# A change to a kernel

A Trainium2 kernel in raw Bass. Each change is traced through the code before it is run; then its result is given, and at the end why.

## The inputs

From the reference program:

~~~python
D_MODEL = 2048
BATCH = 1
SEQ = 256
DEPTH = 2
GRID_W = 64
CTX_LEN = 256
N_MIXERS = 2
N_POOL_LAYERS = (DEPTH + 1) // 2
N_MLA_LAYERS = DEPTH // 2
POOL_WINDOWS = (2, 4, 8, 16)
POOL_GROUPS = len(POOL_WINDOWS)
POOL_GW = D_MODEL // POOL_GROUPS
N_HEADS = 16
Q_LORA = 512
KV_LORA = 512
QK_NOPE = 128
ROPE_DIM = 64
AXIS_DIM = ROPE_DIM // 2
V_DIM = 128
QK_DIM = QK_NOPE + ROPE_DIM
ATTN_SCALE = QK_DIM ** -0.5
ROPE_BASE = 10000.0
Q_BLOCK = 128
D_FF = ((8 * D_MODEL // 3 + 255) // 256) * 256
RMS_EPS = 1e-6
N_MOD = 6
kernel_name = "interleaved_pool_mla_prefix_dit"
_drawn_inputs = setup_inputs
def setup_inputs(seed: int = 0) -> dict:
    key = jax.random.key(seed)
    ks = jax.random.split(key, 18)
    D = D_MODEL
    def nrm(k, shape, scale):
        return jax.random.normal(k, shape, jnp.float32) * scale
    return {
        "x": nrm(ks[0], (BATCH, SEQ, D), 1.0),
        "c": nrm(ks[1], (BATCH, D), 1.0),
        "ctx": nrm(ks[2], (BATCH, CTX_LEN, D), 1.0),
        "c_ctx": nrm(ks[3], (D,), 1.0),
        "ada_w": nrm(ks[4], (DEPTH, D, N_MOD * D), 0.5 * D ** -0.5),
        "ada_b": nrm(ks[5], (DEPTH, N_MOD * D), 0.01),
        "norm_g": 1.0 + nrm(ks[6], (DEPTH, 4, D), 0.05),
        "pool_w": nrm(ks[7], (N_POOL_LAYERS, POOL_GROUPS, POOL_GW, POOL_GW), POOL_GW ** -0.5),
        "pool_scale": 1.0 + nrm(ks[8], (N_POOL_LAYERS, D), 0.1),
        "mla_w_dqkv": nrm(ks[9], (N_MLA_LAYERS, D, Q_LORA + KV_LORA + ROPE_DIM), D ** -0.5),
        "mla_q_norm": 1.0 + nrm(ks[10], (N_MLA_LAYERS, Q_LORA), 0.05),
        "mla_w_uq": nrm(ks[11], (N_MLA_LAYERS, Q_LORA, N_HEADS * QK_DIM), Q_LORA ** -0.5),
        "mla_kv_norm": 1.0 + nrm(ks[12], (N_MLA_LAYERS, KV_LORA), 0.05),
        "mla_w_ukv": nrm(ks[13], (N_MLA_LAYERS, KV_LORA, N_HEADS * (QK_NOPE + V_DIM)), KV_LORA ** -0.5),
        "mla_w_o": nrm(ks[14], (N_MLA_LAYERS, N_HEADS * V_DIM, D), (N_HEADS * V_DIM) ** -0.5),
        "ffn_w1": nrm(ks[15], (DEPTH, D, D_FF), D ** -0.5),
        "ffn_w3": nrm(ks[16], (DEPTH, D, D_FF), D ** -0.5),
        "ffn_w2": nrm(ks[17], (DEPTH, D_FF, D), D_FF ** -0.5),
    }
def setup_inputs(seed=0):
    import zlib
    import numpy as np
    out = dict(_drawn_inputs(seed))
    spreads = {}
    factors = {'mla_q_norm': 8.0, 'mla_kv_norm': 3.955}
    for name, (base, spread) in spreads.items():
        noise = np.random.default_rng([zlib.crc32(name.encode()), seed]).standard_normal(out[name].shape)
        drawn = base * np.exp(spread * noise) if base else spread * noise
        out[name] = __import__('jax').numpy.asarray(drawn.astype(out[name].dtype))
    for name, factor in factors.items():
        out[name] = (out[name] * factor).astype(out[name].dtype)
    return out
~~~

## The kernel

This version passes the check below. Parts that the changes do not touch are left out, as marked.

~~~python
from contextlib import ExitStack
import numpy as np
import concourse.bass as bass
from concourse import mybir
F32 = mybir.dt.float32
F32R = mybir.dt.float32r
ALU = mybir.AluOpType
ACT = mybir.ActivationFunctionType
AX = mybir.AxisListType
P = 128
D = 2048
KT = D // P
SEQ, CTX = 256, 256
TOK = CTX + SEQ
DFF = 5632
# ... lines 16 to 19 left out
LT = LORA // P
# ... lines 21 to 26 left out
RAW_SLOTS = 4
UNIT = 1024
CHUNK = 512
CHUNKS = N_MOD * D // CHUNK
ADA_U = KT * CHUNK // UNIT
FFN_IT = DFF // 256
W_U = KT * 256 // UNIT
W2_U = 2 * D // UNIT
N_TOK = 0
N_ADA0 = N_TOK + 8
N_POOL, M_POOL = N_ADA0 + CHUNKS * ADA_U, 0
N_FFN0, M_FFN0 = N_POOL + 8, M_POOL + 8
ADA_LOOPED = FFN_IT
N_ADA1 = N_FFN0 + FFN_IT * (2 * W_U + W2_U + ADA_U)
N_DQKV, M_DQKV = N_ADA1 + (CHUNKS - ADA_LOOPED) * ADA_U, M_FFN0 + FFN_IT * (2 * W_U + W2_U)
DQKV_U = 4 * 4 + 2
N_HEADS, M_HEADS = N_DQKV + DQKV_U, M_DQKV + DQKV_U
N_WO, M_WO = N_HEADS + 2 * HEADS, M_HEADS + 2 * HEADS
N_FFN1, M_FFN1 = N_WO + 32, M_WO + 32
def program(nc, x, ctx, c, c_ctx, ada_w, ada_b, norm_g, pool_w, pool_scale, w_dqkv, q_norm, w_uq,
            kv_norm, w_ukv, w_o, ffn_w1, ffn_w3, ffn_w2, mats, rope_tables, pool_inv, out):
    stack = ExitStack()
    def sem(name):
        return stack.enter_context(nc.semaphore(name))
# ... lines 51 to 54 left out
    Y_AT, H_AT, U_AT, HC_AT, RAW_AT, SPLIT_AT, MISC_AT = (k * KB for k in (0, 32, 64, 128, 144, 160, 192))
    Y = at("mixer_or_ffn_out", Y_AT, [KT, TOK])
    H = at("stream", H_AT, [KT, TOK])
    U = at("sublayer_in_hilo", U_AT, [2, KT, TOK], F32R)
    HC = at("ffn_hidden_hilo", HC_AT, [2, 2, 2, TOK], F32R)
    RAW = at("raw_units", RAW_AT, [RAW_SLOTS, UNIT])
# ... lines 61 to 68 left out
    COL = misc("scale_gate_cols", [8, 2, KT])
    VEC = misc("param_cols", [P + 2 * 96 + 56])
    SIL = misc("silu_cols", [KT, 32])
    RSTD = misc("rstd", [TOK])
    ACC = misc("square_sum", [TOK])
    SQ = misc("squares", [2, TOK])
    SMALL = misc("softmax_cols", [4, 4])
    ONES = misc("ones", [P])
    assert base + off[0] <= nc.sbuf_usable_end, (off[0], nc.sbuf_usable_end)
    IDENT, SEL, SWAP = MATS[:, 0:P], MATS[:, P:P + 2], MATS[:, P + 2:P + 2 + P]
# ... lines 79 to 82 left out
    TMP = at("norm_tmp", HC_AT, [2, TOK])
# ... lines 84 to 91 left out
    LSQ_KV = at("kv_latent_squares", Y_AT + 18 * KB, [LT, TOK])
# ... lines 93 to 96 left out
    KVL = at("kv_latent_hilo", U_AT, [2, LT, TOK], F32R)
    QL = at("q_latent_hilo", U_AT + 16 * KB, [2, LT, SEQ], F32R)
# ... lines 99 to 101 left out
    V = at("v_hilo", U_AT + 40 * KB, [2, 2, 2, TOK], F32R)
    PT = at("probs_T_hilo", U_AT + 56 * KB, [2, 4, SEQ], F32R)
    KR = at("k_rope_hilo", HC_AT, [2, TOK], F32R)
    PR = at("probs", HC_AT + 4 * KB, [2, 2, TOK])
    QF = at("q_rope_raw", HC_AT + 12 * KB, [SEQ])
    QS = at("q_rope_sin_part", HC_AT + 13 * KB, [SEQ])
    Y1 = at("attn_projected", U_AT + 48 * KB, [KT, SEQ])
    COS, SIN = H[:, 0, 0:SEQ], H[:, 1, 0:SEQ]
    OUTT = at("out_rows", U_AT, [2, D])
    PS = [stack.enter_context(nc.psum_tensor(f"bank{b}", [P, 512], F32)) for b in range(8)]
    raw_full = [sem(f"raw_full{s}") for s in range(RAW_SLOTS)]
    raw_done = [sem(f"raw_done{s}") for s in range(RAW_SLOTS)]
# ... lines 114 to 120 stand in the diff
    col_ready = sem("col_ready")
    out_stored = sem("out_stored")
    def stage_sems(name, *parts):
        return {s: sem(f"{name}_{s}") for s in parts}
    stats = stage_sems("stats", "sq", "acc", "ss", "var", "std", "rstd")
# ... lines 126 to 132 stand in the diff
    norm03, norm10 = norm_stage(3, "t", "h"), norm_stage(4, "t", "hi", "lo")
    norm11, norm12 = norm_stage(5, "t", "h"), norm_stage(6, "t", "hi", "lo")
    norm13 = norm_stage(7, "t", "h")
    pool = {k: sem(f"pool_{k}") for k in ("t", "u", "partial", "s", "m", "d", "hi", "lo", "y")}
    ffn = [{k: sem(f"ffn{l}_{k}") for k in ("silu", "hf", "hi", "lo", "y", "y_free")} for l in range(2)]
    dq = {k: sem(f"dqkv_{k}") for k in ("evac", "sq", "ss", "var", "std", "rstd", "t", "hi", "lo",
                                        "swap", "sin", "cos", "rot", "krhi", "krlo")}
    hd = {k: sem(f"head_{k}") for k in ("qpe", "qn_hi", "qn_lo", "qf", "swap", "sin", "cos", "rot", "qr_hi",
# ... lines 141 to 143 left out
    wo_y = sem("wo_y")
    out_T, out_a, out_b = sem("out_T"), sem("out_a"), sem("out_b")
# ... lines 146 to 148 left out
    def ffn_units(l):
        return 2 * W_U + W2_U + (ADA_U if l == 0 else 0)
    def unit_parts(n, m):
        raw = RAW[:, n % RAW_SLOTS, :]
        slot = m % RAW_SLOTS
        if M_DQKV + 16 <= m < M_DQKV + DQKV_U:
            return [(raw[:, 0:8 * ROPE].rearrange("p (k r) -> p k r", k=8).unsqueeze(2).to_broadcast([P, 8, 2, ROPE]),
                     lambda hl: SPL[:, slot, hl, :].rearrange("p (k h r) -> p k h r", k=8, h=2))]
        if M_HEADS <= m < M_WO and (m - M_HEADS) % 4 < 2:
            cols = raw[:, 0:4 * QK].rearrange("p (k h q) -> p k h q", k=2, h=2)
            def split(hl, lo, hi):
                return SPL[:, slot, hl, 0:4 * QK].rearrange("p (k q) -> p k q", k=2)[:, :, lo:hi].rearrange(
                    "p k (h q) -> p k h q", h=2)
# ... lines 162 to 172 stand in the diff
    def _(sp):
        sp.dma_start(MATS[:, :], mats).then_inc(consts_in, 16)
        def load(n, src, dst=None, rt=0):
            slot = n % RAW_SLOTS
            if n >= RAW_SLOTS:
                sp.wait_ge(raw_done[slot], n // RAW_SLOTS + rt)
            sp.dma_start(RAW[:, slot, :] if dst is None else dst, src).then_inc(raw_full[slot], 16)
# ... lines 180 to 188 stand in the diff
            if n == 1:
                sp.dma_start(ROWS[:, 0, :], norm_g.rearrange("a b (k p) -> (a b k) p", p=P)).then_inc(rows_in, 16)
                for l in range(2):
# ... lines 192 to 198 left out
        with sp.Fori(0, CHUNKS // 2) as i:
            for b in range(2):
                load_chunk(N_ADA0 + b * ADA_U, 0, 2 * i + b, i * (2 * ADA_U // RAW_SLOTS))
        for u in range(8):
            load(N_POOL + u, pool_w[0, u // 2].rearrange("(k p) n -> p k n", p=P)[:, 2 * (u % 2):2 * (u % 2) + 2, :],
                 tiled(N_POOL + u, 2, 512))
        def load_ffn(l, n_base):
# ... lines 206 to 219 stand in the diff
            step = ffn_units(l)
            n = up(n_base, 0)
            with sp.Fori(0, (FFN_IT - 2) // 2) as j:
                for b in range(2):
                    rt = j * (2 * step // RAW_SLOTS)
                    down(up(n + b * step, 2 * j + 1 + b, rt), 2 * j + b, rt)
            n += (FFN_IT - 2) * step
            down(up(n, FFN_IT - 1), FFN_IT - 2)
            down(n + step, FFN_IT - 1)
        load_ffn(0, N_FFN0)
# ... lines 230 to 237 left out
        sp.wait_ge(norm10["hi"], KT)
        sp.wait_ge(norm10["lo"], KT)
# ... lines 240 to 263 left out
    def _(pe):
        def mac3(ps, w_hi, w_lo, x_hi, x_lo, first, last):
            nc.tensor.matmul(ps, w_hi, x_hi, start=first, stop=False)
            nc.tensor.matmul(ps, w_hi, x_lo, start=False, stop=False)
            return nc.tensor.matmul(ps, w_lo, x_hi, start=False, stop=last)
        def split_wait(n, rt=0):
            pe.wait_ge(raw_done[n % RAW_SLOTS], n // RAW_SLOTS + 1 + rt)
        def unit(m):
# ... lines 272 to 291 stand in the diff
        nc.tensor.transpose(PS[4][:, 0:P], ROWS[:, 0, :], IDENT)
        nc.tensor.transpose(PS[4][:, P:P + 96], ROWS[0:96, 1, :], IDENT[0:96, 0:96])
        nc.tensor.transpose(PS[4][:, P + 96:P + 192], ROWS[0:96, 2, :], IDENT[0:96, 0:96])
        nc.tensor.transpose(PS[4][:, S_COL:S_COL + 56], ROWS[0:56, 3, :], IDENT[0:56, 0:56]).then_inc(vec_T, 1)
        for n in range(8):
            full_wait(pe, n)
# ... lines 298 to 300 left out
            for half in range(2):
                for t in range(4):
                    f = (4 * half + t) * P
                    mm = nc.tensor.transpose(PS[2 * (n % 2) + half][:, t * P:(t + 1) * P],
                                             RAW[:, n % RAW_SLOTS, f:f + P], IDENT)
                mm.then_inc(tok_T if half == 0 else raw_done[n % RAW_SLOTS], 1)
        pe.wait_ge(ones_ready, 1)
# ... lines 308 to 311 left out
        def chunk0(n, b, chunk, rt=0, waits=True):
            if waits:
                pe.wait_ge(ada_row, chunk - 1)
            ada_product(n, PS[b], rt)
        def select0(b, chunk, waits=True):
            pe.wait_ge(ada_row, chunk + 1)
            if waits:
                pe.wait_ge(mod_ready, 2 * (chunk - 1))
            ada_select(SQ[:, b, :], PS[2 + b])
        chunk0(N_ADA0, 0, 0, waits=False)
        chunk0(N_ADA0 + ADA_U, 1, 1, waits=False)
# ... lines 323 to 332 left out
        for u in range(8):
            g, m = u // 2, M_POOL + u
            split_wait(N_POOL + u)
            pe.wait_ge(pool["lo"], 2 * (u + 1))
            w_hi, w_lo = unit(m)
# ... lines 338 to 342 left out
            for k2 in range(2):
                kt = 2 * u + k2
                for t in range(4):
                    f = k2 * 512 + t * P
                    mm = mac3(PS[4 * (g % 2) + t][:, :], w_hi[:, f:f + P], w_lo[:, f:f + P],
                              U[:, 0, kt, :], U[:, 1, kt, :], kt % 4 == 0, kt % 4 == 3)
            mm.then_inc(mult_done, 1)
# ... lines 350 to 384 stand in the diff
                for u in range(W2_U):
                    split_wait(n + u, rt)
                    w_hi, w_lo = unit(m + u)
                    for b in range(4):
                        pe.wait_ge(s["y_free"], 16 * i + 4 * u + b + 1)
                        for f2 in range(2):
                            f = f2 * 512 + b * P
                            mm = mac3(PS[4 + b][:, 0:nt], w_hi[:, f:f + P], w_lo[:, f:f + P],
                                      HC[:, slot, 0, f2, 0:nt], HC[:, slot, 1, f2, 0:nt], f2 == 0, f2 == 1)
                        mm.then_inc(s["y"] if b < 3 else mult_done, 1)
            n, m = up(n_base, m_base, 0, first=True)
# ... lines 396 to 407 left out
        for k in range(CHUNKS - ADA_LOOPED):
            chunk = CHUNKS + ADA_LOOPED + k
            pe.wait_ge(ffn[0]["y_free"], 4 + 16 * FFN_IT)
            pe.wait_ge(mod_ready, 2 * chunk)
            ada_product(N_ADA1 + k * ADA_U, PS[4])
            pe.wait_ge(ada_row, chunk + 1)
# ... lines 414 to 416 left out
        for pr in range(4):
            c0, nt = (CTX, SEQ) if pr < 2 else (0, TOK)
            for u in range(4):
# ... lines 420 to 423 left out
                w_hi, w_lo = unit(m)
                for k4 in range(4):
                    kt = 4 * u + k4
                    for a in range(2):
                        f = k4 * 256 + a * P
                        mm = mac3(PS[2 * pr + a][:, 0:nt], w_hi[:, f:f + P], w_lo[:, f:f + P],
# ... lines 430 to 432 left out
        for u in range(2):
            split_wait(N_DQKV + 16 + u)
            w_hi, w_lo = unit(M_DQKV + 16 + u)
            for k8 in range(8):
                kt = 8 * u + k8
                mm = mac3(PS[0][:, :], w_hi[:, k8 * P:k8 * P + P], w_lo[:, k8 * P:k8 * P + P],
# ... lines 439 to 441 left out
        for kt in range(LT):
            nc.tensor.matmul(PS[2][:, 0:SEQ], ONES[:, :], LSQ_Q[:, kt, :], start=kt == 0, stop=kt == LT - 1)
        for kt in range(LT):
            mm = nc.tensor.matmul(PS[3][:, :], ONES[:, :], LSQ_KV[:, kt, :], start=kt == 0, stop=kt == LT - 1)
# ... lines 446 to 448 left out
        def project(pair, m, rt=0, first=False, vslot=0):
# ... lines 450 to 464 left out
            for part in range(3):
                ps = PS[0][:, part * SEQ:(part + 1) * SEQ] if part < 2 else PS[1][:, 0:SEQ]
                for k in range(LT):
                    mm = mac3(ps, cols(k, 0, part), cols(k, 1, part), QL[:, 0, k, :], QL[:, 1, k, :], k == 0, k == LT - 1)
# ... lines 469 to 490 left out
        def scores(pair, a, first=False):
# ... lines 492 to 505 left out
        def weigh(pair, a, vslot, first=False):
            h = 2 * pair + a
            for qt in range(2):
# ... lines 509 to 511 left out
                for j in range(4):
                    mm = nc.tensor.transpose(PS[6 + qt][:, j * P:(j + 1) * P], PR[:, a, qt, j * P:(j + 1) * P], IDENT)
# ... lines 514 to 519 left out
            for j in range(4):
                mm = mac3(PS[1][:, a * SEQ:(a + 1) * SEQ], V[:, vslot, 0, a, j * P:(j + 1) * P],
                          V[:, vslot, 1, a, j * P:(j + 1) * P], PT[:, 0, j, :], PT[:, 1, j, :], j == 0, j == 3)
            mm.then_inc(hd["o"], 1)
        def head_pair(pair, m, vslot, rt=0, first_weigh=False):
# ... lines 525 to 530 left out
        project(0, M_HEADS, first=True)
        scores(0, 0, first=True)
        scores(0, 1, first=True)
# ... lines 534 to 540 left out
        def project_out(n, m, dp, bank, rt=0, waits=True):
            for u in range(4):
# ... lines 543 to 545 left out
                w_hi, w_lo = unit(m + u)
                for k4 in range(4):
                    h = 4 * u + k4
                    for a in range(2):
                        f = k4 * 256 + a * P
                        mm = mac3(PS[bank + a][:, 0:SEQ], w_hi[:, f:f + P], w_lo[:, f:f + P],
# ... lines 552 to 562 left out
        for t in range(2):
            for q in range(4):
                pe.wait_ge(norm13["h"], 4 * q + 4)
                if t == 0 and q == 0:
                    pe.wait_ge(norm13["rstd"], norm13["one0"] + 1)
                for j in range(4):
                    kt = 4 * q + j
                    mm = nc.tensor.transpose(PS[4 * t + q][:, j * P:(j + 1) * P],
                                             H[:, kt, CTX + t * P:CTX + (t + 1) * P], IDENT)
                mm.then_inc(out_T, 1)
    @block.scalar
    def _(act):
        def split_hi(n, m, rt=0, mt=0):
            full_wait(act, n, rt)
            if m >= RAW_SLOTS:
                act.wait_ge(mult_done, m - RAW_SLOTS + 1 + mt * RAW_SLOTS)
            for raw, split in unit_parts(n, m):
                ins = nc.scalar.activation(split(0), raw, ACT.Copy)
            ins.then_inc(hi_ready, 1)
        def copy(dst, src):
            return nc.scalar.activation(dst, src, ACT.Copy)
        def squares(s, src, src_ready, n_tok):
            with act.Fori(0, KT // 2) as j:
                for b in range(2):
# ... lines 587 to 593 stand in the diff
            nc.scalar.activation(RSTD[:, 0:n_tok], ACC[:, 0:n_tok], ACT.Sqrt).then_inc(s["std"], 1)
        def apply_hi(s, l, shift, segs):
            def tile(kt, b):
                act.wait_ge(s["t"], kt + 1)
                for q, c0, w in segs:
                    ins = nc.scalar.activation(U[:, 0, kt, c0:c0 + w], TMP[:, b, c0:c0 + w], ACT.Identity,
                                               bias=MOD[:, l, q, bass.ds(shift * KT + kt, 1)])
                ins.then_inc(s["hi"], 1)
            with act.Fori(0, KT // 2) as j:
# ... lines 603 to 607 left out
        act.wait_ge(sil_zero, 1)
        for q in range(2):
            v = VEC[:, S_COL + (1 - q) * KT:S_COL + (2 - q) * KT]
            nc.scalar.activation(SIL[:, :, q], v, ACT.Silu).then_inc(sil_ready, 1)
# ... lines 612 to 614 left out
            copy(H[:, k:k + 4, (n // 2) * P:(n // 2 + 1) * P],
                 PS[2 * (n % 2)][:, :].rearrange("p (k t) -> p k t", k=4)).then_inc(tok_a, 1)
        act.wait_ge(tok_a, 8)
# ... lines 618 to 649 stand in the diff
        for u in range(8):
            if u < 4:
                split_hi(N_POOL + 4 + u, M_POOL + 4 + u)
            if u % 2 == 1:
                act.wait_ge(mult_done, M_POOL + u + 1)
                g = u // 2
                for t in range(4):
                    kt = 4 * g + t
                    nc.scalar.activation(Y[:, kt, :], PS[4 * (g % 2) + t][:, :], ACT.Copy,
                                         scale=VEC[:, PS_COL + kt:PS_COL + kt + 1]).then_inc(pool["y"], 1)
# ... lines 660 to 665 stand in the diff
            def iteration(n, m, i, slot, rt=0, mt=0, up_only=False):
                for t in range(W_U):
                    split_hi(n + ffn_ahead(l, t, up_only), m + t + 4, rt, mt)
                act.wait_ge(s["lo"], 2 * i)
# ... lines 670 to 693 stand in the diff
        act.wait_ge(norm01["rstd"], norm01["one0"] + 1)
        squares(norm02, lambda kt: H[:, kt, :], norm01["h"], TOK)
        root(norm02, TOK)
        apply_hi(norm02, 0, 3, both)
# ... lines 698 to 704 stand in the diff
        squares(norm03, lambda kt: Y[:, kt, :], None, TOK)
        root(norm03, TOK)
        act.wait_ge(norm03["rstd"], norm03["one0"] + 1)
# ... lines 708 to 710 left out
        for pr in range(4):
# ... lines 712 to 715 left out
            act.wait_ge(mult_done, M_DQKV + 4 * pr + 4)
            for a in range(2):
                dst = CQ[:, 2 * pr + a, :] if pr < 2 else CKV[:, 2 * pr - 4 + a, :]
                nt = SEQ if pr < 2 else TOK
                copy(dst, PS[2 * pr + a][:, 0:nt]).then_inc(dq["evac"], 1)
# ... lines 721 to 723 left out
        act.wait_ge(mult_done, M_DQKV + DQKV_U)
# ... lines 725 to 727 left out
        nc.scalar.activation(RSTD[:, :], ACC[:, :], ACT.Sqrt).then_inc(dq["std"], 1)
# ... lines 729 to 743 left out
        def head_project(pair, m, vslot, rt=0, mt=0, last=False):
# ... lines 745 to 783 left out
        def head_pair(pair, m, vslot, rt=0, mt=0, last=False):
# ... lines 785 to 803 left out
        def out_evac(dp, m, bank, mt=0):
            act.wait_ge(mult_done, m + 4 + mt * RAW_SLOTS)
            for a in range(2):
                kt = 2 * dp + a
                copy(Y1[:, kt, :], PS[bank + a][:, 0:SEQ]).then_inc(wo_y, 1)
        act.wait_ge(hd["pt_lo"], 2 * HEADS)
        with act.Fori(0, 3) as j:
            for b in range(2):
                for u in range(4):
                    split_hi(N_WO + 4 + 4 * b + u, M_WO + 4 + 4 * b + u, j * 2, j * 2)
                out_evac(2 * j + b, M_WO + 4 * b, 2 + 2 * b, j * 2)
        for u in range(4):
# ... lines 816 to 822 stand in the diff
        squares(norm12, lambda kt: H[:, kt, CTX:TOK], norm11["h"], SEQ)
        root(norm12, SEQ)
        apply_hi(norm12, 1, 3, latent)
        run_ffn(1, N_FFN1, M_FFN1, SEQ)
        act.wait_ge(ffn[1]["y_free"], 4 + 16 * FFN_IT)
# ... lines 828 to 834 left out
    def _(dve):
        def split_lo(n, m, rt=0, mt=0):
            dve.wait_ge(hi_ready, m + 1 + mt * RAW_SLOTS)
            for raw, split in unit_parts(n, m):
                ins = nc.vector.tensor_tensor(split(1), raw, split(0).bitcast(F32), ALU.subtract)
            ins.then_inc(raw_done[n % RAW_SLOTS], 1)
# ... lines 841 to 852 stand in the diff
            nc.vector.tensor_scalar(ACC[:, 0:n_tok], PS[7][:, 0:n_tok], 1.0 / D, EPS, ALU.mult, ALU.add).then_inc(s["var"], 1)
            dve.wait_ge(s["std"], s["one0"] + 1)
            nc.vector.reciprocal(RSTD[:, 0:n_tok], RSTD[:, 0:n_tok]).then_inc(s["rstd"], 1)
            dve.wait_ge(s["rstd"], s["one0"] + 1)
        def update(s, src, col, segs, c0, n_tok):
            def product(kt, b, waits=True):
                if waits:
                    dve.wait_ge(s["h"], kt - 1)
                for q, t0, w in segs:
                    o = t0 - c0
                    ins = nc.vector.scalar_tensor_tensor(TMP[:, b, o:o + w], src(kt, o, w), COL[:, col, q, bass.ds(kt, 1)],
                                                         RSTD[:, o:o + w], ALU.mult, ALU.mult)
                ins.then_inc(s["t"], 1)
            def add(kt, b):
                dve.wait_ge(s["t"], kt + 1)
                nc.vector.tensor_tensor(H[:, kt, c0:c0 + n_tok], H[:, kt, c0:c0 + n_tok], TMP[:, b, 0:n_tok],
                                        ALU.add).then_inc(s["h"], 1)
            product(0, 0, waits=False)
            product(1, 1, waits=False)
            add(0, 0)
            with dve.Fori(0, KT // 2 - 1) as j:
                for b in range(2):
                    product(2 * j + 2 + b, b)
                    add(2 * j + 1 + b, 1 - b)
            add(KT - 1, 1)
        def apply(s, l, shift, col, segs, c0):
            def product(kt, b, waits=True):
                if waits:
                    dve.wait_ge(s["lo"], kt - 1)
                for q, t0, w in segs:
                    ins = nc.vector.scalar_tensor_tensor(TMP[:, b, t0:t0 + w], H[:, kt, t0:t0 + w],
# ... lines 884 to 886 left out
            def lo(kt, b):
                dve.wait_ge(s["hi"], kt + 1)
                for q, t0, w in segs:
                    ins = nc.vector.scalar_tensor_tensor(U[:, 1, kt, t0:t0 + w], TMP[:, b, t0:t0 + w],
# ... lines 891 to 906 left out
        def scale_gate(l, part):
            for q in range(2):
# ... lines 909 to 911 left out
                if part % 2 == 0:
                    ins = nc.vector.scalar_tensor_tensor(COL[:, 4 * l + part, q, :], src, 1.0, g, ALU.add, ALU.mult)
                else:
                    ins = nc.vector.tensor_tensor(COL[:, 4 * l + part, q, :], src, g, ALU.mult)
            ins.then_inc(col_ready, 1)
            dve.wait_ge(col_ready, 4 * l + part + 1)
        for n in range(8):
            dve.wait_ge(raw_done[n % RAW_SLOTS], n // RAW_SLOTS + 1)
# ... lines 920 to 931 left out
        def pooled_tile(kt, g):
            for q, t0, w in both:
                ins = nc.vector.scalar_tensor_tensor(TMP[:, 0, t0:t0 + w], H[:, kt, t0:t0 + w],
                                                     COL[:, 0, q, bass.ds(kt, 1)], RSTD[:, t0:t0 + w],
                                                     ALU.mult, ALU.mult)
# ... lines 937 to 943 stand in the diff
            ins.then_inc(pool["m"], 1)
# ... lines 945 to 951 stand in the diff
            with dve.Fori(0, 2) as j:
                for b in range(2):
# ... lines 954 to 962 stand in the diff
        dve.wait_ge(mod_ready, 2 * CHUNKS)
        for part in range(1, 4):
            scale_gate(0, part)
        def run_ffn(l, n_base, m_base, nt):
            s = ffn[l]
            step = ffn_units(l)
            def hidden(m, i, mt):
                for a in range(2):
                    dve.wait_ge(s["silu"], 2 * i + a + 1)
                    dve.wait_ge(mult_done, m + 2 * W_U + mt * RAW_SLOTS)
                    nc.vector.tensor_tensor(SQ[:, a, 0:nt], SQ[:, a, 0:nt], PS[2 + a][:, 0:nt],
                                            ALU.mult).then_inc(s["hf"], 1)
            def hidden_lo(i, slot):
                for a in range(2):
                    dve.wait_ge(s["hf"], 2 * i + a + 1)
# ... lines 978 to 984 stand in the diff
                    mod_columns(1, CHUNKS + i, i, PS[5])
            def add_down(m, i, u, mt=0):
                for b in range(4):
                    if b < 3:
                        dve.wait_ge(s["y"], 3 * (4 * i + u) + b + 1)
                    else:
                        dve.wait_ge(mult_done, m + 1 + mt * RAW_SLOTS)
                    kt = 4 * u + b
                    nc.vector.tensor_tensor(Y[:, kt, 0:nt], Y[:, kt, 0:nt], PS[4 + b][:, 0:nt],
                                            ALU.add).then_inc(s["y_free"], 1)
            def iteration(n, m, i, slot, rt=0, mt=0):
                up(n, m, i, rt, mt)
                dve.wait_ge(s["y_free"], 4 + 16 * (i - 1))
                for u in range(W2_U):
                    add_down(m + 2 * W_U + u, i - 1, u, mt)
# ... lines 1000 to 1007 stand in the diff
                    iteration(n + b * step, m + 12 * b, 2 * j + 1 + b, 1 - b, j * (2 * step // RAW_SLOTS), j * 6)
            n, m = n + (FFN_IT - 2) * step, m + (FFN_IT - 2) * 12
            iteration(n, m, FFN_IT - 1, 1)
# ... lines 1011 to 1017 stand in the diff
        reciprocal_root(norm02, TOK)
        apply(norm02, 0, 3, 2, both, 0)
        run_ffn(0, N_FFN0, M_FFN0, TOK)
        for k in range(CHUNKS - ADA_LOOPED):
            mod_columns(1, CHUNKS + ADA_LOOPED + k, ADA_LOOPED + k, PS[5])
        prime(N_DQKV, M_DQKV)
# ... lines 1024 to 1035 left out
        nc.vector.tensor_scalar(ACC[:, :], PS[3][:, :], 1.0 / LORA, EPS, ALU.mult, ALU.add).then_inc(dq["var"], 1)
# ... lines 1037 to 1068 left out
        def head_project(pair, m, vslot, rt=0, mt=0, last=False):
# ... lines 1070 to 1114 left out
        def head_pair(pair, m, vslot, rt=0, mt=0, last=False):
# ... lines 1116 to 1127 left out
        head_pair(7, M_HEADS + 28, 1, last=True)
        prime(N_WO, M_WO)
        for a in range(2):
            weigh_lo(HEADS // 2 - 1, a)
        with dve.Fori(0, 3) as j:
            for k in range(8):
# ... lines 1134 to 1140 stand in the diff
        reciprocal_root(norm12, SEQ)
        apply(norm12, 1, 3, 6, latent, CTX)
        run_ffn(1, N_FFN1, M_FFN1, SEQ)
        add_squares(norm13, SEQ)
        reciprocal_root(norm13, SEQ)
        update(norm13, lambda kt, o, w: Y[:, kt, o:o + w], 7, latent, CTX, SEQ)
# ... lines 1147 to 1150 left out
    @block.gpsimd
    def _(gp):
        nc.gpsimd.memset(ONES[:, :], 1.0).then_inc(ones_ready, 1)
# ... lines 1154 to 1165 stand in the diff
                lo, hi = lo + left, hi - right
                dst = (PA, PB)[step % 2]
                if step:
                    gp.wait_ge(pool["partial"], 2 * g * (g - 1) + (kt - 4 * g) * g + step)
                ins = nc.gpsimd.tensor_tensor(dst[:, :, lo:hi], src[:, :, lo - left:hi - left],
                                              src[:, :, lo + right:hi + right], ALU.add)
                ins.then_inc(pool["s"] if step == g else pool["partial"], 1)
                src = dst
        for g in range(4):
# ... lines 1175 to 1186 stand in the diff
        gp.wait_ge(norm01["t"], KT)
        nc.gpsimd.memset(Y[:, :, :], 0.0).then_inc(ffn[0]["y_free"], 4)
        gp.wait_ge(norm03["std"], norm03["one0"] + 1)
        add_squares(norm10, TOK)
        gp.wait_ge(mult_done, M_DQKV + DQKV_U)
        nc.gpsimd.memset(QR[ROPE:P, :, 0, :].bitcast(F32), 0.0).then_inc(hd["qr_zero"], 1)
        nc.gpsimd.memset(QR[0:ROPE, :, 1, :].bitcast(F32), 0.0).then_inc(hd["qr_zero"], 1)
        gp.wait_ge(norm11["std"], norm11["one0"] + 1)
        add_squares(norm12, SEQ)
        gp.wait_ge(mult_done, M_WO + 32)
        nc.gpsimd.memset(Y[:, :, 0:SEQ], 0.0).then_inc(ffn[1]["y_free"], 4)
# ... lines 1198 to 1230 left out
~~~

## The check

Each version is built for the chip and then run in the instruction-level simulator with its race detector on. The run must end, and the outputs must be finite and agree with the reference within bounds. A version can fail by a data race, a semaphore race, a deadlock, NaN or inf, wrong values, a read of memory that it has not written, or a refusal by the build. The simulator fills memory that was never written with NaN and refuses most reads of bytes that still belong to an earlier tile.

## Change 1, to the kernel above

~~~diff
--- before.py
+++ after.py
@@ -114,7 +114,7 @@
     hi_ready = sem("hi_ready")
     mult_done = sem("mult_done")
     consts_in, rows_in, tables_in, pinv_in = sem("consts_in"), sem("rows_in"), sem("tables_in"), sem("pinv_in")
-    ones_ready, sil_zero, pads_zero = sem("ones_ready"), sem("sil_zero"), sem("pads_zero")
+    ones_ready, sil_zero = sem("ones_ready"), sem("sil_zero")
     vec_T, vec_ready, sil_ready = sem("vec_T"), sem("vec_ready"), sem("sil_ready")
     tok_T, tok_a, tok_b = sem("tok_T"), sem("tok_a"), sem("tok_b")
     ada_row, sel_done, mod_ready = sem("ada_row"), sem("sel_done"), sem("mod_ready")
@@ -126,7 +126,7 @@
     def norm_stage(k, *parts):
         s = {p: sem(f"norm{k}_{p}") for p in parts}
         s.update(stats)
-        s.update(sq0=k * KT, acc0=k * (KT + 1), one0=k)
+        s.update(sq0=k * KT, acc0=k * (KT + 2), one0=k)
         return s
     n0 = norm_stage(0)
     norm01, norm02 = norm_stage(1, "t", "h"), norm_stage(2, "t", "hi", "lo")
@@ -162,11 +162,13 @@
             return [(cols[:, :, :, 0:NOPE], lambda hl: split(hl, 0, 2 * NOPE)),
                     (cols[:, :, :, NOPE:QK], lambda hl: split(hl, 2 * NOPE, 2 * QK))]
         return [(raw, lambda hl: SPL[:, slot, hl, :])]
+    def ffn_place(l, t):
+        return t + (min(t, ADA_U) if l == 0 else 0)
     def ffn_ahead(l, t, up_only):
         size = 2 * W_U + (0 if up_only else W2_U)
         if t + 4 >= size:
-            return ffn_units(l) - (W2_U if up_only else 0) + t + 4 - size
-        return t + 4 + (ADA_U if l == 0 and t + 4 >= W_U else 0)
+            return ffn_units(l) - (W2_U if up_only else 0) + ffn_place(l, t + 4 - size)
+        return ffn_place(l, t + 4)
     def full_wait(eng, n, rt=0):
         eng.wait_ge(raw_full[n % RAW_SLOTS], 16 * (n // RAW_SLOTS + 1) + 16 * rt)
     @block.sync
@@ -180,9 +182,11 @@
         def tiled(n, k, w):
             return RAW[:, n % RAW_SLOTS, 0:k * w].rearrange("p (k w) -> p k w", k=k)
         def load_chunk(n, l, chunk, rt=0):
+            for q in range(ADA_U):
+                load_chunk_unit(n + q, l, chunk, q, rt)
+        def load_chunk_unit(n, l, chunk, q, rt=0):
             w = ada_w[l].rearrange("(k p) n -> p k n", p=P)
-            for q in range(ADA_U):
-                load(n + q, w[:, 2 * q:2 * q + 2, bass.ds(chunk * CHUNK, CHUNK)], tiled(n + q, 2, CHUNK), rt)
+            load(n, w[:, 2 * q:2 * q + 2, bass.ds(chunk * CHUNK, CHUNK)], tiled(n, 2, CHUNK), rt)
         for n in range(8):
             src = (ctx if n < 4 else x)[0].rearrange("(t p) d -> t p d", p=P)[(n // 2) % 2]
             load(N_TOK + n, src[:, (n % 2) * UNIT:(n % 2 + 1) * UNIT])
@@ -206,14 +210,12 @@
             w13 = [w[l].rearrange("(k p) n -> p k n", p=P) for w in (ffn_w1, ffn_w3)]
             w2 = ffn_w2[l].rearrange("(f p) n -> p f n", p=P)
             def up(n, i, rt=0):
-                for mat in range(2):
-                    for u in range(W_U):
-                        load(n + u, w13[mat][:, 4 * u:4 * u + 4, bass.ds(i * 256, 256)], tiled(n + u, 4, 256), rt)
-                    n += W_U
-                    if l == 0 and mat == 0:
-                        load_chunk(n, 1, i, rt)
-                        n += ADA_U
-                return n
+                for t in range(2 * W_U):
+                    u, k = t % W_U, n + ffn_place(l, t)
+                    load(k, w13[t // W_U][:, 4 * u:4 * u + 4, bass.ds(i * 256, 256)], tiled(k, 4, 256), rt)
+                    if l == 0:
+                        load_chunk_unit(k + 1, 1, i, t, rt)
+                return n + ffn_place(l, 2 * W_U)
             def down(n, i, rt=0):
                 for u in range(W2_U):
                     load(n + u, w2[:, bass.ds(i * 2, 2), 512 * u:512 * u + 512], tiled(n + u, 2, 512), rt)
@@ -272,20 +274,22 @@
             return SPL[:, m % RAW_SLOTS, 0, :], SPL[:, m % RAW_SLOTS, 1, :]
         def ada_product(n, bank, rt=0):
             for q in range(ADA_U):
-                full_wait(pe, n + q, rt)
-                for k2 in range(2):
-                    kt = 2 * q + k2
-                    g = kt % 4
-                    mm = nc.tensor.matmul(bank[32 * g:32 * g + 32, :], SIL[:, kt, :],
-                                          RAW[:, (n + q) % RAW_SLOTS, k2 * CHUNK:(k2 + 1) * CHUNK],
-                                          start=kt < 4, stop=kt >= KT - 4, tile_position=(0, 32 * g))
-                mm.then_inc(raw_done[(n + q) % RAW_SLOTS], 1)
+                ada_unit(n + q, q, bank, rt)
+        def ada_unit(n, q, bank, rt=0):
+            full_wait(pe, n, rt)
+            for k2 in range(2):
+                kt = 2 * q + k2
+                g = kt % 4
+                mm = nc.tensor.matmul(bank[32 * g:32 * g + 32, :], SIL[:, kt, :],
+                                      RAW[:, n % RAW_SLOTS, k2 * CHUNK:(k2 + 1) * CHUNK],
+                                      start=kt < 4, stop=kt >= KT - 4, tile_position=(0, 32 * g))
+            mm.then_inc(raw_done[n % RAW_SLOTS], 1)
         def ada_select(row, bank):
             for t in range(4):
                 mm = nc.tensor.matmul(bank[:, 2 * t:2 * t + 2], row[:, P * t:P * t + P], SEL, start=True, stop=True)
             mm.then_inc(sel_done, 1)
         def square_sum(s, n_tok):
-            pe.wait_ge(s["acc"], s["acc0"] + KT + 1)
+            pe.wait_ge(s["acc"], s["acc0"] + KT + 2)
             nc.tensor.matmul(PS[7][:, 0:n_tok], ONES[:, :], ACC[:, 0:n_tok], start=True, stop=True).then_inc(s["ss"], 1)
         pe.wait_ge(consts_in, 16)
         pe.wait_ge(rows_in, 16 * 8)
@@ -350,35 +354,34 @@
         def run_ffn(l, n_base, m_base, norm, c0, nt):
             s = ffn[l]
             step = ffn_units(l)
-            def up(n, m, i, rt=0, mt=0, first=False):
+            def up(n, m, i, rt=0, first=False):
                 if not first:
                     pe.wait_ge(s["silu"], 2 * i)
-                for mat in range(2):
-                    if mat == 1 and not first:
+                    if l == 0:
+                        pe.wait_ge(s["y_free"], 4 + 16 * (i - 1))
+                for t in range(2 * W_U):
+                    mat, u = t // W_U, t % W_U
+                    k = n + ffn_place(l, t)
+                    if t == W_U and not first:
                         pe.wait_ge(s["hf"], 2 * i)
-                    for u in range(W_U):
-                        split_wait(n + u, rt)
-                        if first and mat == 0:
-                            pe.wait_ge(norm["lo"], 4 * u + 4)
-                        w_hi, w_lo = unit(m + u)
-                        for k4 in range(4):
-                            kt = 4 * u + k4
-                            for a in range(2):
-                                f = k4 * 256 + a * P
-                                mm = mac3(PS[2 * mat + a][:, 0:nt], w_hi[:, f:f + P], w_lo[:, f:f + P],
-                                          U[:, 0, kt, c0:c0 + nt], U[:, 1, kt, c0:c0 + nt], kt == 0, kt == KT - 1)
-                        mm.then_inc(mult_done, 1)
-                    n, m = n + W_U, m + W_U
-                    if l == 0 and mat == 0:
-                        if not first:
-                            pe.wait_ge(s["y_free"], 4 + 16 * (i - 1))
-                        ada_product(n, PS[4], rt)
-                        n += ADA_U
+                    split_wait(k, rt)
+                    if first and mat == 0:
+                        pe.wait_ge(norm["lo"], 4 * u + 4)
+                    w_hi, w_lo = unit(m + t)
+                    for k4 in range(4):
+                        kt = 4 * u + k4
+                        for a in range(2):
+                            f = k4 * 256 + a * P
+                            mm = mac3(PS[2 * mat + a][:, 0:nt], w_hi[:, f:f + P], w_lo[:, f:f + P],
+                                      U[:, 0, kt, c0:c0 + nt], U[:, 1, kt, c0:c0 + nt], kt == 0, kt == KT - 1)
+                    mm.then_inc(mult_done, 1)
+                    if l == 0:
+                        ada_unit(k + 1, t, PS[4], rt)
                 if l == 0:
                     pe.wait_ge(ada_row, CHUNKS + i + 1)
                     ada_select(ACC[:, :], PS[5])
-                return n, m
-            def down(n, m, i, slot, rt=0, mt=0, ada=True):
+                return n + ffn_place(l, 2 * W_U), m + 2 * W_U
+            def down(n, m, i, slot, rt=0, ada=True):
                 pe.wait_ge(s["lo"], 2 * (i + 1))
                 if l == 0 and ada:
                     pe.wait_ge(mod_ready, 2 * (CHUNKS + i + 2))
@@ -587,7 +590,7 @@
                     kt = 2 * j + b
                     if src_ready is not None:
                         act.wait_ge(src_ready, kt + 1)
-                    act.wait_ge(s["acc"], s["acc0"] + kt)
+                    act.wait_ge(s["acc"], s["acc0"] + kt + 1)
                     nc.scalar.activation(SQ[:, b, 0:n_tok], src(kt), ACT.Square).then_inc(s["sq"], 1)
         def root(s, n_tok):
             act.wait_ge(s["var"], s["one0"] + 1)
@@ -618,32 +621,31 @@
         act.wait_ge(tok_b, 8)
         squares(n0, lambda kt: H[:, kt, :], None, TOK)
         root(n0, TOK)
-        def ada_evac(n, bank, row, rt=0, turn=0):
-            act.wait_ge(raw_done[(n + ADA_U - 1) % RAW_SLOTS], (n + ADA_U - 1) // RAW_SLOTS + 1 + rt)
+        def ada_evac(n, bank, row, rt=0):
+            act.wait_ge(raw_done[n % RAW_SLOTS], n // RAW_SLOTS + 1 + rt)
             copy(row, bank[:, :]).then_inc(ada_row, 1)
         act.wait_ge(n0["std"], n0["one0"] + 1)
         for b in range(2):
-            ada_evac(N_ADA0 + b * ADA_U, PS[b], SQ[:, b, :])
+            ada_evac(N_ADA0 + (b + 1) * ADA_U - 1, PS[b], SQ[:, b, :])
         def evac_pair(j, first_chunk):
             for b in range(2):
                 chunk = first_chunk + 2 * j + b
                 act.wait_ge(sel_done, chunk - 1)
-                ada_evac(N_ADA0 + (first_chunk + b) * ADA_U, PS[b], SQ[:, b, :], j * (2 * ADA_U // RAW_SLOTS))
+                ada_evac(N_ADA0 + (first_chunk + b + 1) * ADA_U - 1, PS[b], SQ[:, b, :], j * (2 * ADA_U // RAW_SLOTS))
         with act.Fori(0, 3) as j:
             evac_pair(j, 2)
         with act.Fori(0, KT // 2) as j:
             for b in range(2):
                 kt = 2 * j + b
                 act.wait_ge(sel_done, 8 + kt - 1)
-                ada_evac(N_ADA0 + (8 + b) * ADA_U, PS[b], SQ[:, b, :], j * (2 * ADA_U // RAW_SLOTS))
+                ada_evac(N_ADA0 + (9 + b) * ADA_U - 1, PS[b], SQ[:, b, :], j * (2 * ADA_U // RAW_SLOTS))
                 act.wait_ge(pool["t"], kt + 1)
-                act.wait_ge(pads_zero, 1)
-                act.wait_ge(pool["d"], kt)
+                act.wait_ge(pool["d"], kt + 1)
                 for q, c0, w in both:
                     ins = nc.scalar.activation(PU[:, q, PAD:PAD + w], TMP[:, 0, c0:c0 + w], ACT.Identity,
                                                bias=MOD[:, 0, q, bass.ds(kt, 1)])
                 ins.then_inc(pool["u"], 1)
-                act.wait_ge(pool["d"], kt + 1)
+                act.wait_ge(pool["d"], kt + 2)
                 copy(U[:, 0, kt, :], PD[:, :]).then_inc(pool["hi"], 1)
         for k in range(4):
             split_hi(N_POOL + k, M_POOL + k)
@@ -660,6 +662,10 @@
         def prime(n, m):
             for k in range(RAW_SLOTS):
                 split_hi(n + k, m + k)
+        def prime_ffn(l, n, m, late=False):
+            early = RAW_SLOTS - (1 if l == 0 else 0)
+            for t in range(early, RAW_SLOTS) if late else range(early):
+                split_hi(n + ffn_place(l, t), m + t)
         def run_ffn(l, n_base, m_base, nt):
             s = ffn[l]
             step = ffn_units(l)
@@ -670,24 +676,25 @@
                 act.wait_ge(mult_done, m + W_U + mt * RAW_SLOTS)
                 for a in range(2):
                     nc.scalar.activation(SQ[:, a, 0:nt], PS[a][:, 0:nt], ACT.Silu).then_inc(s["silu"], 1)
+                late = 1 if up_only else 0
+                for t in range(W_U, 2 * W_U - late):
+                    split_hi(n + ffn_ahead(l, t, up_only), m + t + 4, rt, mt)
                 if l == 0:
                     act.wait_ge(mod_ready, 2 * (CHUNKS + i))
-                    ada_evac(n + W_U, PS[4], ACC[:, :], rt)
-                for t in range(W_U, 2 * W_U):
-                    split_hi(n + ffn_ahead(l, t, up_only), m + t + 4, rt, mt)
+                    ada_evac(n + ffn_place(l, 2 * W_U - 1) + 1, PS[4], ACC[:, :], rt)
                 for a in range(2):
                     act.wait_ge(s["hf"], 2 * i + a + 1)
                     copy(HC[:, slot, 0, a, 0:nt], SQ[:, a, 0:nt]).then_inc(s["hi"], 1)
-                if not up_only:
-                    for t in range(2 * W_U, 2 * W_U + W2_U):
-                        split_hi(n + ffn_ahead(l, t, False), m + t + 4, rt, mt)
+                for t in range(2 * W_U - late, 2 * W_U + (0 if up_only else W2_U)):
+                    split_hi(n + ffn_ahead(l, t, up_only), m + t + 4, rt, mt)
+            prime_ffn(l, n_base, m_base, late=True)
             iteration(n_base, m_base, 0, 0, up_only=True)
             n, m = n_base + step - W2_U, m_base + 8
             with act.Fori(0, (FFN_IT - 2) // 2) as j:
                 for b in range(2):
                     iteration(n + b * step, m + 12 * b, 2 * j + 1 + b, 1 - b, j * (2 * step // RAW_SLOTS), j * 6)
             iteration(n + (FFN_IT - 2) * step, m + (FFN_IT - 2) * 12, FFN_IT - 1, 1)
-        prime(N_FFN0, M_FFN0)
+        prime_ffn(0, N_FFN0, M_FFN0)
         act.wait_ge(mod_ready, 2 * CHUNKS)
         squares(norm01, lambda kt: Y[:, kt, :], pool["y"], TOK)
         root(norm01, TOK)
@@ -698,7 +705,7 @@
         run_ffn(0, N_FFN0, M_FFN0, TOK)
         for k in range(CHUNKS - ADA_LOOPED):
             act.wait_ge(mod_ready, 2 * (CHUNKS + ADA_LOOPED + k))
-            ada_evac(N_ADA1 + k * ADA_U, PS[4], ACC[:, :])
+            ada_evac(N_ADA1 + (k + 1) * ADA_U - 1, PS[4], ACC[:, :])
         prime(N_DQKV, M_DQKV)
         act.wait_ge(ffn[0]["y_free"], 4 + 16 * FFN_IT)
         act.wait_ge(mod_ready, 4 * CHUNKS)
@@ -816,7 +823,7 @@
             split_hi(N_WO + 28 + u, M_WO + 28 + u)
         out_evac(6, M_WO + 24, 2)
         out_evac(7, M_WO + 28, 4)
-        prime(N_FFN1, M_FFN1)
+        prime_ffn(1, N_FFN1, M_FFN1)
         squares(norm11, lambda kt: Y1[:, kt, :], wo_y, SEQ)
         root(norm11, SEQ)
         act.wait_ge(norm11["rstd"], norm11["one0"] + 1)
@@ -841,12 +848,12 @@
         def low(dst, src, hi):
             return nc.vector.tensor_tensor(dst, src, hi.bitcast(F32), ALU.subtract)
         def add_squares(s, n_tok):
-            nc.vector.memset(ACC[:, 0:n_tok], 0.0).then_inc(s["acc"], 1)
+            nc.vector.memset(ACC[:, 0:n_tok], 0.0).then_inc(s["acc"], 2)
             with dve.Fori(0, KT // 2) as j:
                 for b in range(2):
                     kt = 2 * j + b
                     dve.wait_ge(s["sq"], s["sq0"] + kt + 1)
-                    dve.wait_ge(s["acc"], s["acc0"] + kt + 1)
+                    dve.wait_ge(s["acc"], s["acc0"] + kt + 2)
                     nc.vector.tensor_tensor(ACC[:, 0:n_tok], ACC[:, 0:n_tok], SQ[:, b, 0:n_tok], ALU.add).then_inc(s["acc"], 1)
         def reciprocal_root(s, n_tok):
             dve.wait_ge(s["ss"], s["one0"] + 1)
@@ -937,7 +944,6 @@
             ins.then_inc(pool["t"], 1)
             dve.wait_ge(pool["s"], kt + 1)
             total = (PA, PB, PA, PB)[g]
-            dve.wait_ge(pool["lo"], kt)
             for q in range(2):
                 ins = nc.vector.tensor_tensor(PD[:, q * SEQ:(q + 1) * SEQ], total[:, q, PAD:PAD + SEQ],
                                               PINV[:, g, :], ALU.mult)
@@ -945,7 +951,7 @@
             dve.wait_ge(pool["m"], kt + 1)
             by_seq = PD[:, :].rearrange("p (q t) -> p q t", q=2)
             nc.vector.tensor_tensor(by_seq, by_seq, PU[:, :, PAD:PAD + SEQ], ALU.subtract).then_inc(pool["d"], 1)
-            dve.wait_ge(pool["d"], kt + 1)
+            dve.wait_ge(pool["d"], kt + 2)
             dve.wait_ge(pool["hi"], kt + 1)
             low(U[:, 1, kt, :], PD[:, :], U[:, 0, kt, :]).then_inc(pool["lo"], 1)
         for g in range(4):
@@ -954,9 +960,14 @@
                     kt = 2 * j + 4 * g + b
                     pooled_tile(kt, g)
                     mod_columns(0, 8 + kt, 8 + kt, PS[2 + b])
+                    dve.wait_ge(pool["lo"], kt + 1)
         def prime(n, m):
             for k in range(RAW_SLOTS):
                 split_lo(n + k, m + k)
+        def prime_ffn(l, n, m, late=False):
+            early = RAW_SLOTS - (1 if l == 0 else 0)
+            for t in range(early, RAW_SLOTS) if late else range(early):
+                split_lo(n + ffn_place(l, t), m + t)
         prime(N_POOL, M_POOL)
         for k in range(4):
             split_lo(N_POOL + 4 + k, M_POOL + 4 + k)
@@ -978,7 +989,7 @@
                     dve.wait_ge(s["hi"], 2 * i + a + 1)
                     low(HC[:, slot, 1, a, 0:nt], SQ[:, a, 0:nt], HC[:, slot, 0, a, 0:nt]).then_inc(s["lo"], 1)
             def up(n, m, i, rt=0, mt=0, up_only=False):
-                for t in range(2 * W_U):
+                for t in range(2 * W_U - (1 if up_only else 0)):
                     split_lo(n + ffn_ahead(l, t, up_only), m + t + 4, rt, mt)
                 hidden(m, i, mt)
                 if l == 0:
@@ -1000,8 +1011,10 @@
                     if u == 0:
                         hidden_lo(i, slot)
                     split_lo(n + ffn_ahead(l, 2 * W_U + u, False), m + 2 * W_U + u + 4, rt, mt)
+            prime_ffn(l, n_base, m_base, late=True)
             up(n_base, m_base, 0, up_only=True)
             hidden_lo(0, 0)
+            split_lo(n_base + ffn_ahead(l, 2 * W_U - 1, True), m_base + 2 * W_U + 3)
             n, m = n_base + step - W2_U, m_base + 8
             with dve.Fori(0, (FFN_IT - 2) // 2) as j:
                 for b in range(2):
@@ -1011,7 +1024,7 @@
             dve.wait_ge(s["y_free"], 4 + 16 * (FFN_IT - 1))
             for u in range(W2_U):
                 add_down(m + 12 + u, FFN_IT - 1, u)
-        prime(N_FFN0, M_FFN0)
+        prime_ffn(0, N_FFN0, M_FFN0)
         add_squares(norm01, TOK)
         reciprocal_root(norm01, TOK)
         update(norm01, lambda kt, o, w: Y[:, kt, o:o + w], 1, both, 0, TOK)
@@ -1134,7 +1147,7 @@
                 split_lo(N_WO + 4 + k, M_WO + 4 + k, j * 2, j * 2)
         for k in range(28, 32):
             split_lo(N_WO + k, M_WO + k)
-        prime(N_FFN1, M_FFN1)
+        prime_ffn(1, N_FFN1, M_FFN1)
         add_squares(norm11, SEQ)
         reciprocal_root(norm11, SEQ)
         update(norm11, lambda kt, o, w: Y1[:, kt, o:o + w], 5, latent, CTX, SEQ)
@@ -1154,12 +1167,12 @@
         nc.gpsimd.memset(SIL[:, :, :], 0.0).then_inc(sil_zero, 1)
         for buf in (PU, PA, PB):
             ins = nc.gpsimd.memset(buf[:, :, :], 0.0)
-        ins.then_inc(pads_zero, 1)
-        gp.wait_ge(pads_zero, 1)
+        ins.then_inc(pool["d"], 1)
+        gp.wait_ge(pool["d"], 1)
         width = SEQ + 2 * PAD
         def window_sums(kt, g):
             gp.wait_ge(pool["u"], kt + 1)
-            gp.wait_ge(pool["d"], kt)
+            gp.wait_ge(pool["d"], kt + 1)
             lo, hi, src = 0, width, PU
             for step in range(g + 1):
                 left, right = (1, 0) if step == 0 else (1 << (step - 1), 1 << (step - 1))
@@ -1175,12 +1188,12 @@
             with gp.Fori(0, 4) as j:
                 window_sums(j + 4 * g, g)
         def add_squares(s, n_tok):
-            nc.gpsimd.memset(ACC[:, 0:n_tok], 0.0).then_inc(s["acc"], 1)
+            nc.gpsimd.memset(ACC[:, 0:n_tok], 0.0).then_inc(s["acc"], 2)
             with gp.Fori(0, KT // 2) as j:
                 for b in range(2):
                     kt = 2 * j + b
                     gp.wait_ge(s["sq"], s["sq0"] + kt + 1)
-                    gp.wait_ge(s["acc"], s["acc0"] + kt + 1)
+                    gp.wait_ge(s["acc"], s["acc0"] + kt + 2)
                     nc.gpsimd.tensor_tensor(ACC[:, 0:n_tok], ACC[:, 0:n_tok], SQ[:, b, 0:n_tok], ALU.add).then_inc(s["acc"], 1)
         gp.wait_ge(norm01["std"], norm01["one0"] + 1)
         add_squares(norm02, TOK)
~~~

### Trace

1. The diff in order.
   - `pads_zero` goes.
   - `acc0` becomes `k * (KT + 2)`.
   - `ffn_place` and `ffn_ahead` map FFN split index t to a raw unit, alternating weight and ada units when l == 0.
   - The sync queue gets `load_chunk_unit` and an interleaved `up`.
   - PE gets `ada_unit`; `square_sum` waits for KT+2; `up` interleaves ada into PS[4], with the `y_free` wait moved to its head.
   - ACT: the `acc` and pool `d` thresholds rise by 1, `ada_evac` takes the last unit, `prime_ffn` has a late part, and the iteration's split order changes.
   - DVE: the memset adds 2 to `acc`, the pool `lo` wait moves, `prime_ffn` is added, and the last split of the up-only trip moves.
   - GpSimd: the pad memset adds 1 to `d`, and its `acc` counts change.

2. Are the `acc` counts consistent? One stage adds 2 + 16 = 18 = KT+2, matching `acc0`. ACT at kt=0 waits acc0+1 and at kt=1 acc0+2; the memset meets both. At kt=2 it waits acc0+3, the add of square 0, before SQ slot 0 is rewritten. At kt=15, acc0+16 is the add of kt=13, same slot. PE waits acc0+18. The next GpSimd memset waits for the previous stage's `std`, so no increment of the next stage reaches a pending wait. The counts close.

3. Do the pool counts hold? The pad memset takes `d` to 1. ACT at kt=0 waits 1 before writing PU; GpSimd waits 1. DVE's subtract takes it to 2, and ACT's copy and DVE's `low` wait kt+2 = 2. At kt=15 the final value is 17 = kt+2. DVE can increment only after `pool["s"]`, which comes after the pads, so the two sources are ordered. The `lo` wait for kt+1 now stands at the end of each tile, before the next write of PD. Closed.

4. Constants: KT=16, ADA_U = 8, W_U = 4, W2_U = 4, FFN_IT = 22, CHUNKS = 24. N_FFN0 = 8+192+8 = 208, step = 20 for l=0, N_ADA1 = 208+440 = 648. `ffn_place(0,t)` is 0,2,...,14 for t=0..7 and 16..19 for t=8..11. Ada unit t is at 2t+1. Sync, PE and the down units at 16..19 agree on this.

5. Does priming hang? Early splits take offsets 0, 2, 4. Offset 6 is loaded after 5, which needs ada unit 1 consumed in slot 1, so t=3 is late. The late split follows `apply_hi`/`apply`; PE then runs t=0 and ada unit 1, offset 5 loads, then 6. It closes.

6. First trip, up_only. t=0..3 splits offsets 8,10,12,14; offset 14 needs 13, which needs ada 9, consumed after PE's t=4, whose weight is offset 8. t=4..6 gives 16 + 0,2,4 = 16,18,20; offset 20 needs ada 15, consumed at t=7. t=7 gives 22, which needs ada 17 from the next `up`; it is placed after evacuation and the hidden copies on both engines. PE passes `silu` 2 and `ada_row`. Closed.

7. Middle trip. t=8..11 gives 20 + place(0..3) = 20,22,24,26, relative to the trip's base. The next trip's weights are at place(0..3) beyond 20, so this is right. Offset 26 needs ada 21, consumed in PE's next `up`, which waits for `y_free` 4+16i. DVE runs `add_down(..., 3)` before its last split, so that wait can be met.

8. PS[4]: could ada writes overlap the down product? `up` waits `y_free` 4+16(i-1), so DVE has read all earlier down banks. The next down waits `mod_ready` 2*(CHUNKS+i+1) for trip i, after ACT's evacuation. In the first `up`, `norm["lo"]` comes after the pool evacuation. The four accumulation groups lie in separate quadrants, and the Trainium skill's page "PSUM — Partial Sum Buffer" puts the zero region per bank and quadrant, so interleaving with banks 0 to 3 clears nothing. Closed.

9. Last trip for l=0, i=21. Its base is n = 208 + 16 + 20*20 = 624. Sync issues `down(up(n, FFN_IT - 1), FFN_IT - 2)`, units 624..643, then `down(n + step, FFN_IT - 1)`, the contiguous units 644..647, and then ada chunks from 648. Which units do ACT and DVE split? `iteration(...)` is called with up_only False, so for t=8..11 the branch `t + 4 >= size` with size 12 returns `ffn_units(l) ... + ffn_place(l, t + 4 - size)` = 20+0, 20+2, 20+4, 20+6. These are units 644, 646, 648, 650. No up trip follows here, only a down, so 644,645,646,647 were needed. The removed formula `+ t + 4 - size` gave these.

10. Does something else mark 645? PE's last down runs `split_wait(n + u, rt)`; for u=1 it is `raw_done[1]` >= 645//4+1 = 162. Units of slot 1 up to 641 number 161. Only DVE's `split_lo` increments for a down unit, and DVE now picks slot 2, slot 0, slot 2. So `raw_done[1]` stays at 161.

11. Could a later increment rescue it? Sync loads 648 into slot 0 once 644 is done, then 649 needs `raw_done[1]` >= 649//4 = 162 and blocks. Unit 650 is behind 649 on the same queue. ACT's last `split_hi` waits raw_full[2] >= 16*(650//4+1) = 2608, but unit 646 leaves 2592. DVE waits for that `hi_ready`. The increment for ada unit 649 would come from PE, itself stuck at 645. Sync, ACT, DVE and PE form a closed wait.

12. Is an earlier fault visible on the way? Split reads of 646 and 648 each wait for their full load, and split destinations wait for `mult_done`, so no race arises there. For l=1, `ffn_place` is the identity and the last trip is right. Space does not grow.

13. Forecast: the riskier interleavings close through PE's consumption and the late primes, but the final trip of layer 0 applies the interleaved map to a contiguous down block. Unit 645 is never split, on any schedule, so a deadlock is expected near the end of the first FFN.

Verdict before the run: it deadlocks (chance of passing: 3 in 100).

### Result

The version deadlocked.

~~~text
DeadlockException: Deadlock detected!
simulate(): machine quiescent with 6 timeline(s) still parked — deadlock:
  Core 0: DVE waits for ACT, ACT waits for SP, SP waits for PE, PE waits for DVE.
  The program has branches, so an instruction said to be still to come may never run.
  Core 0: DVE is stuck at I-9905 (TensorTensor, kernel.py:846): hi_ready (Sem108) is 271 and must be >= 272. ACT I-7168 (Activation, kernel.py:583) would add 1, but comes 1 instruction after I-7167, where ACT is stuck; 106 more instructions would add to it.
  Core 0: ACT is stuck at I-7167 (EventSemaphore, just before kernel.py:583): raw_full2 (Sem102) is 2592 and must be >= 2608. SP I-588 (DMACopy, kernel.py:181) would add 16, but comes 1 instruction after I-586, where SP is stuck; 22 more instructions would add to it.
  Core 0: SP is stuck at I-586 (DMACopy, kernel.py:181): raw_done1 (Sem105) is 161 and must be >= 162. PE I-3030 (Matmult, kernel.py:283) would add 1, but comes 79 instructions after I-2937, where PE is stuck; 30 more instructions would add to it.
  Core 0: PE is stuck at I-2937 (EventSemaphore, just before kernel.py:268): raw_done1 (Sem105) is 161 and must be >= 162. DVE I-9948 (TensorTensor, kernel.py:846) would add 1, but comes 23 instructions after I-9905, where DVE is stuck; 30 more instructions would add to it.
  Core 0: PL is stuck at I-11814 (EventSemaphore, just before kernel.py:1191): stats_std (Sem131) is 3 and must be >= 4. ACT I-7221 (Activation, kernel.py:597) would add 1, but comes 26 instructions after I-7167, where ACT is stuck; 4 more instructions would add to it.
~~~

## Trying a fix

Steps 9 to 11 found this: DVE lacks `hi_ready` 272, ACT `raw_full2` 2608 (unit 650), and SP and PE both `raw_done1` 162, which unit 645 owes. Only the last trip needs contiguous look-ahead, so both its callers must say so.

~~~diff
--- before.py
+++ after.py
@@ -165,8 +165,9 @@
     def ffn_place(l, t):
         return t + (min(t, ADA_U) if l == 0 else 0)
-    def ffn_ahead(l, t, up_only):
+    def ffn_ahead(l, t, up_only, last=False):
         size = 2 * W_U + (0 if up_only else W2_U)
         if t + 4 >= size:
-            return ffn_units(l) - (W2_U if up_only else 0) + ffn_place(l, t + 4 - size)
+            k = t + 4 - size
+            return ffn_units(l) - (W2_U if up_only else 0) + (k if last else ffn_place(l, k))
         return ffn_place(l, t + 4)
     def full_wait(eng, n, rt=0):
@@ -670,5 +671,5 @@
             s = ffn[l]
             step = ffn_units(l)
-            def iteration(n, m, i, slot, rt=0, mt=0, up_only=False):
+            def iteration(n, m, i, slot, rt=0, mt=0, up_only=False, last=False):
                 for t in range(W_U):
                     split_hi(n + ffn_ahead(l, t, up_only), m + t + 4, rt, mt)
@@ -687,5 +688,5 @@
                     copy(HC[:, slot, 0, a, 0:nt], SQ[:, a, 0:nt]).then_inc(s["hi"], 1)
                 for t in range(2 * W_U - late, 2 * W_U + (0 if up_only else W2_U)):
-                    split_hi(n + ffn_ahead(l, t, up_only), m + t + 4, rt, mt)
+                    split_hi(n + ffn_ahead(l, t, up_only, last), m + t + 4, rt, mt)
             prime_ffn(l, n_base, m_base, late=True)
             iteration(n_base, m_base, 0, 0, up_only=True)
@@ -694,5 +695,5 @@
                 for b in range(2):
                     iteration(n + b * step, m + 12 * b, 2 * j + 1 + b, 1 - b, j * (2 * step // RAW_SLOTS), j * 6)
-            iteration(n + (FFN_IT - 2) * step, m + (FFN_IT - 2) * 12, FFN_IT - 1, 1)
+            iteration(n + (FFN_IT - 2) * step, m + (FFN_IT - 2) * 12, FFN_IT - 1, 1, last=True)
         prime_ffn(0, N_FFN0, M_FFN0)
         act.wait_ge(mod_ready, 2 * CHUNKS)
@@ -1004,5 +1005,5 @@
                     nc.vector.tensor_tensor(Y[:, kt, 0:nt], Y[:, kt, 0:nt], PS[4 + b][:, 0:nt],
                                             ALU.add).then_inc(s["y_free"], 1)
-            def iteration(n, m, i, slot, rt=0, mt=0):
+            def iteration(n, m, i, slot, rt=0, mt=0, last=False):
                 up(n, m, i, rt, mt)
                 dve.wait_ge(s["y_free"], 4 + 16 * (i - 1))
@@ -1011,5 +1012,5 @@
                     if u == 0:
                         hidden_lo(i, slot)
-                    split_lo(n + ffn_ahead(l, 2 * W_U + u, False), m + 2 * W_U + u + 4, rt, mt)
+                    split_lo(n + ffn_ahead(l, 2 * W_U + u, False, last), m + 2 * W_U + u + 4, rt, mt)
             prime_ffn(l, n_base, m_base, late=True)
             up(n_base, m_base, 0, up_only=True)
@@ -1021,5 +1022,5 @@
                     iteration(n + b * step, m + 12 * b, 2 * j + 1 + b, 1 - b, j * (2 * step // RAW_SLOTS), j * 6)
             n, m = n + (FFN_IT - 2) * step, m + (FFN_IT - 2) * 12
-            iteration(n, m, FFN_IT - 1, 1)
+            iteration(n, m, FFN_IT - 1, 1, last=True)
             dve.wait_ge(s["y_free"], 4 + 16 * (FFN_IT - 1))
             for u in range(W2_U):
~~~

ACT and DVE now split units 644 to 647 in the last trip, so each slot's `raw_done` reaches 162 before the ada loads from 648. Looped trips keep the interleaved map, and layer 1 is unchanged because its map is the identity. Split counts and space stay the same. The remaining risk is a race or deadlock after layer 0 that the first one hid; the later ada units and layer 1's late split close by count, so a pass is likely. Chance of passing: 88 in 100.

The patched version passed the check.

The run confirms that units 644 to 647 were what the last trip owed, and that no hidden fault shows up to the end; it says nothing of a chip, where the patched version was not run. The patch cures the fault and gives up no part of the change. "each slot's `raw_done` reaches 162 before the ada loads from 648" overstates it: each load waits for its own slot alone, 648 for slot 0.

## Why change 1 failed

The code sets the rule: each unit that PE awaits with `split_wait` must be split under its own number, in load order, while ada units are taken with `full_wait`. Before the change, an up block began with four consecutive weight units, so `+ t + 4 - size` fitted both a next up block and the final down block. The cycle consists of the program's own semaphore waits, so a chip would hang too (not run).

The trace in hindsight. The forecast of a deadlock was right, and steps 9 to 11 decided it. Step 10 relied on PE's final `down` call, whose lines are left out; the message's PE wait on `raw_done1` confirms it. Steps 5 to 7 name an ada unit by its raw offset, not by the index t of step 4: "ada unit 1" in step 5 is the one at offset 1, which has index 0. The failing run bears out steps 5 to 7 only in that the simulator got through the early and middle trips without a hang. The pass of the patched version adds that the counts after layer 0, and the late split of layer 1, close as well.

To carry over. When a look-ahead index map is changed to follow an interleaved load order, evaluate it for the last trip as well, where the block that follows may have another layout, and list the units split against the units loaded and awaited.
